# A change to a kernel

A Trainium2 kernel in Tile. Each change is traced through the code before it is run; then its result is given, and at the end why.

## The inputs

From the reference program:

~~~python
D_MODEL = 1024
BATCH = 1
SEQ = 512
DEPTH = 1
GRID_W = 64
HEAD_DIM = 64
NA_HEADS = 8
NA_KH_MAX = 8
NA_KW = 16
NA_QBLK = 16
NA_BAND = 2 * NA_KW
NA_W = NA_HEADS * HEAD_DIM
GQA_HEADS = 8
GQA_KV_HEADS = 2
GQA_QBLK = 128
ROPE_THETA = 10000.0
GQA_Q_W = GQA_HEADS * HEAD_DIM
GQA_KV_W = GQA_KV_HEADS * HEAD_DIM
MEM_TOKENS = 256
MEM_HEADS = 4
MEM_HEAD_DIM = 128
MEM_W = MEM_HEADS * MEM_HEAD_DIM
N_BRANCH = 3
BRANCH_WIDTH = 512
GATE_W = N_BRANCH * D_MODEL
IN_W = 3 * NA_W + GQA_Q_W + 2 * GQA_KV_W + MEM_W + GATE_W
N_EXPERTS = 16
EC_CAPACITY_FACTOR = 2
D_FF_EXPERT = 1024
LN_EPS = 1e-5
RMS_EPS = 1e-6
DN_ALPHA = (2 * DEPTH) ** 0.25
DN_BETA = (8 * DEPTH) ** -0.25
NEG_INF = -1e30
kernel_name = "hybrid_natten_gqa_mem_ec_moe_deepnorm"
_drawn_inputs = setup_inputs
def setup_inputs(seed: int = 0) -> dict:
    key = jax.random.key(seed)
    ks = jax.random.split(key, 20)
    def nrm(k, shape, scale):
        return jax.random.normal(k, shape, jnp.float32) * scale
    return {
        "x": nrm(ks[0], (BATCH, SEQ, D_MODEL), 1.0),
        "mem": nrm(ks[1], (BATCH, MEM_TOKENS, D_MODEL), 1.0),
        "w_in": nrm(ks[2], (DEPTH, D_MODEL, IN_W), D_MODEL ** -0.5),
        "b_gate": nrm(ks[3], (DEPTH, GATE_W), 0.1),
        "na_rpb": nrm(ks[4], (DEPTH, NA_HEADS, 2 * NA_KH_MAX - 1, 2 * NA_KW - 1), 0.05),
        "gqa_q_gain": 1.0 + nrm(ks[5], (DEPTH, HEAD_DIM), 0.1),
        "gqa_k_gain": 1.0 + nrm(ks[6], (DEPTH, HEAD_DIM), 0.1),
        "w_mem_kv": nrm(ks[7], (DEPTH, D_MODEL, 2 * MEM_W), D_MODEL ** -0.5),
        "w_branch": nrm(ks[8], (DEPTH, N_BRANCH, BRANCH_WIDTH, D_MODEL), BRANCH_WIDTH ** -0.5),
        "w_out": nrm(ks[9], (DEPTH, D_MODEL, D_MODEL), D_MODEL ** -0.5 * DN_BETA),
        "ln1_g": 1.0 + nrm(ks[10], (DEPTH, D_MODEL), 0.1),
        "ln1_b": nrm(ks[11], (DEPTH, D_MODEL), 0.02),
        "w_router": nrm(ks[12], (DEPTH, D_MODEL, N_EXPERTS), D_MODEL ** -0.5),
        "w_gate_up": nrm(ks[13], (DEPTH, N_EXPERTS, D_MODEL, 2 * D_FF_EXPERT), D_MODEL ** -0.5),
        "w_down": nrm(ks[14], (DEPTH, N_EXPERTS, D_FF_EXPERT, D_MODEL), D_FF_EXPERT ** -0.5 * DN_BETA),
        "ln2_g": 1.0 + nrm(ks[15], (DEPTH, D_MODEL), 0.1),
        "ln2_b": nrm(ks[16], (DEPTH, D_MODEL), 0.02),
    }
def setup_inputs(seed=0):
    import zlib
    import numpy as np
    out = dict(_drawn_inputs(seed))
    spreads = {}
    factors = {'b_gate': 8.0,
     'na_rpb': 26.693,
     'gqa_q_gain': 8.0,
     'gqa_k_gain': 8.0,
     'ln1_b': 2.799,
     'ln2_b': 2.869}
    for name, (base, spread) in spreads.items():
        noise = np.random.default_rng([zlib.crc32(name.encode()), seed]).standard_normal(out[name].shape)
        drawn = base * np.exp(spread * noise) if base else spread * noise
        out[name] = __import__('jax').numpy.asarray(drawn.astype(out[name].dtype))
    for name, factor in factors.items():
        out[name] = (out[name] * factor).astype(out[name].dtype)
    return out
~~~

## The kernel

This version passes the check below. Parts that the changes do not touch are left out, as marked.

~~~python
import math
from contextlib import ExitStack
import concourse.bass as bass
import concourse.tile as tile
from concourse import mybir
from concourse.masks import make_identity
from concourse._compat import with_exitstack
F32 = mybir.dt.float32
F32R = mybir.dt.float32r
F16 = mybir.dt.float16
I32 = mybir.dt.int32
AF = mybir.ActivationFunctionType
# ... lines 13 to 15 left out
P = 128
D = 1024
S = 512
KD = 8
NT = 4
NEXP = 16
CAP = 64
# ... lines 23 to 33 left out
STAY = ("Ma", "Mb", "hi", "t", "tmp", "oh", "lo", "G1a", "G1b")
# ... lines 35 to 38 left out
LAST_ROWS = "bf"
# ... lines 40 to 47 left out
def expert_order():
    order = []
    for e in range(NEXP):
# ... lines 51 to 54 left out
        order += [("gu", e, k) for k in range(lead, KD)]
# ... lines 56 to 82 left out
def layer_kernel(ctx: ExitStack, tc: tile.TileContext, xt, xn, first0, wu, bgate, rpb, gains, wrt,
# ... lines 84 to 89 left out
    cp = ctx.enter_context(tc.tile_pool(name="cp", bufs=1))
# ... lines 91 to 93 left out
    mp = mixers.enter_context(tc.tile_pool(name="mp", bufs=1, reuse_waits="tile"))
    ps = ctx.enter_context(tc.tile_pool(name="ps", bufs=1, space=PSUM))
    ctx.enter_context(tc.manual_schedule())
    def R(tag, shape, name, dt=F32, bufs=None):
        return pools.get(tag, rp if tag in STAY else mp).tile(shape, dt, name=name, tag=tag, bufs=bufs)
# ... lines 99 to 101 left out
    PS_BUFS = {"mm": 3, "S0": 1, "S1": 1, "T0": 1, "T1": 1, "Y": 1}
# ... lines 103 to 113 left out
    def RH(tag, name, dt=F32R):
        return Halves(*(R(tag + c, [P, 4, S], name + c, dt) for c in "ab"))
    turn = {"S": 0, "T": 0}
    def PB(tag, name, shape=(P, 512), ix=None):
        if tag in turn:
            if ix is None:
                ix = turn[tag]
                turn[tag] = 1 - ix
            tag += str(ix)
        return ps.tile(list(shape), F32, name=name, tag=tag, bufs=PS_BUFS[tag])
    def small(shape, name, dt=F32, bufs=2):
        return sp.tile(shape, dt, name=name, tag=name, bufs=bufs)
    def hi_lo(hi, lo, src):
        nc.scalar.copy(hi, src)
        nc.vector.tensor_tensor(lo, src, hi.bitcast(F32), op=ALU.subtract)
# ... lines 129 to 144 left out
    def hi_tile(i):
        return R(("hi", "hiB", "hi3")[i % 3], [P, 1024], f"whi{i}", F32R)
    class Stream:
# ... lines 148 to 167 left out
        def _split(self):
# ... lines 169 to 172 left out
            if i in HOMES:
                both = R(HOMES[i], [P, 2, 1024], f"whl{i}", F32R)
                hi, lo = both[:, 0], both[:, 1]
            else:
                hi = hi_tile(i)
                lo = lo_tile(i)
            hi_lo(hi, lo, raw)
            self.hl[i] = (hi, lo)
# ... lines 181 to 196 left out
    after = {}
    ws = Stream()
    fr = [R(t, [P, 2, 768], f"first{j}") for j, t in enumerate(("A2", "Ma"))]
    fh = [R(t, [P, 2, 768], f"firsth{j}", F32R) for j, t in enumerate(("A3", "E0"))]
    fl = [R(t, [P, 2, 768], f"firstl{j}", F32R) for j, t in enumerate(("A4", "Mb"))]
# ... lines 202 to 212 left out
    xr = [R("A0", [P, 4, S], "xr0"), R("A1", [P, 4, S], "xr1")]
# ... lines 214 to 246 left out
    table = cp.tile([P, CAP + 48], F32, name="iota_t")
    iota_t, minus_half = table[:, :CAP], table[:, CAP:CAP + NT]
    nc.gpsimd.memset(minus_half, -0.5)
    nc.sync.dma_start(iota_t, iota)
    lnT = cp.tile([P, 5, KD], F32, name="lnT")
    nc.sync.dma_start(lnT[:, :2], lnt)
    gT = cp.tile([P, KD], F32, name="gT")
    nc.gpsimd.tensor_scalar(gT, lnT[:, 0], 1.0 / X_SCALE, None, op0=ALU.mult)
    def t_piece(acc, whi, wlo, rh, rl, nk):
        for k in range(nk):
            w_h, w_l = whi(k), wlo(k)
            nc.tensor.matmul(acc, w_h, rh[:, k], start=(k == 0), stop=False)
            nc.tensor.matmul(acc, w_h, rl[:, k], start=False, stop=False)
            nc.tensor.matmul(acc, w_l, rh[:, k], start=False, stop=(k == nk - 1))
    def t_unit(acc, u, rh, rl):
        h = u[0].rearrange("p (k c) -> p k c", k=KD)
        lo = u[1].rearrange("p (k c) -> p k c", k=KD)
        t_piece(acc, lambda k: h[:, k], lambda k: lo[:, k], rh, rl, KD)
    def n_chunk(acc, us, ah, al, m, hooks={}):
        c = slice(m * P, (m + 1) * P)
        for k in range(KD):
# ... lines 268 to 272 left out
            nc.tensor.matmul(acc, al[:, k, c], h, start=False, stop=(k == KD - 1))
    def first_unit(acc):
        for i in range(4):
            ks = (2 * i, 2 * i + 1)
            for k in ks:
                nc.tensor.matmul(acc, first_part(fh, k, 512, P), memh[:, k], start=(k == 0), stop=False)
            for k in ks:
                nc.tensor.matmul(acc, first_part(fh, k, 512, P), meml[:, k], start=False, stop=False)
                nc.tensor.matmul(acc, first_part(fl, k, 512, P), memh[:, k], start=False, stop=(k == KD - 1))
# ... lines 282 to 285 left out
    def g_mem():
# ... lines 287 to 290 left out
        qm = [R(t, [P, 4, S], f"qmT{t}", F32R) for t in ("A2", "Ma")]
        ST.update(mkT=mk, mv=mv, qmT=qm)
        def k_item(h):
            u, = ws.take()
            ws.prefetch()
            acc = PB("mm", f"mk{h}")
# ... lines 297 to 304 left out
        def q_item(h):
            u, = ws.take()
            ws.prefetch()
            acc = PB("mm", f"qm{h}")
            t_unit(acc, u, xh, xl)
            yield
            nc.scalar.activation(qm[0][:, h], acc, AF.Copy, scale=1.0 / math.sqrt(128.0))
            nc.vector.scalar_tensor_tensor(qm[1][:, h], acc, 1.0 / math.sqrt(128.0), qm[0][:, h].bitcast(F32),
                                           op0=ALU.mult, op1=ALU.subtract)
        def v_item(q):
            us = ws.take(2)
            for m in range(2):
                acc = PB("mm", f"mv{q}{m}")
# ... lines 318 to 332 left out
    def rope_stages(q, zs, nh, which):
# ... lines 334 to 347 left out
        def s3():
            nc.vector.tensor_tensor(z, z, rs[:, :, None].to_broadcast([P, n, 64]), op=ALU.mult)
            nc.vector.tensor_tensor(z, z, gain_t[:, which, None, :].to_broadcast([P, n, 64]), op=ALU.mult)
        def s4(part):
# ... lines 352 to 355 left out
            cb = csn_t[:, :, 0, None, :].to_broadcast([P, NT, nh, 32])
            sb = csn_t[:, :, 1, None, :].to_broadcast([P, NT, nh, 32])
            if part == 0:
# ... lines 359 to 361 left out
            else:
                for i, op in enumerate((ALU.subtract, ALU.add)):
                    nc.vector.tensor_tensor(d2[:, :, :, :, i], t2[:, :, :, :, i], u2[:, :, :, :, i], op=op)
        s4a, s4b = (lambda: s4(0)), (lambda: s4(1))
        def heads_T(pair):
            tp = PB("mm", f"rT{q}{pair}", (P, NT, P))
# ... lines 368 to 394 left out
    def g_gqa():
        kk = R("A7", [P, 4, S], "kk", F32R)
        b1t = R("B1", [P, 2, 1024], "vgt")
        vg = b1t[:, 0, :512].rearrange("p (m f) -> p m f", m=NT)
        ST.update(khh=kk[:, 0:2], klo=kk[:, 2:4], vg=vg, qs=(R("A4", [P, 4, S], "qs0", F32R), R("A8", [P, 4, S], "qs1", F32R)),
                  rope=(R("VS", [P, 1024], "ropesq"), b1t[:, 1]), zr=R("B0", [P, 2, 1024], "ropeout"))
        for q in range(3):
            us = ws.take(2)
            zs = ST["A5" if q % 2 else "A6"][:, 1, :512 if q == 0 else 1024].rearrange("p (m c) -> p m c", m=NT)
            for m in range(NT):
                acc = PB("mm", f"gq{q}{m}")
# ... lines 406 to 414 left out
    def g_na_v():
        v = R("B0", [P, NT, S], "v_na")
        ST["v_na"] = v
        us = ws.take(4)
        for m in range(NT):
            acc = PB("mm", f"nv{m}")
            c = slice(m * P, (m + 1) * P)
            for k in range(KD):
# ... lines 423 to 425 left out
                nc.tensor.matmul(acc, xl[:, k, c], h, start=False, stop=(k == KD - 1))
# ... lines 427 to 431 left out
        vs = R("VS", [P, 3, S], "v_shift")
# ... lines 433 to 435 left out
    def gate_piece(g, j, dst):
        u, = ws.take()
        ws.prefetch()
        acc = PB("mm", f"gate{g}{j}")
        t_unit(acc, u, xh, xl)
        return lambda: nc.scalar.activation(dst, acc, AF.Tanh, bias=bg_t[:, g * 8 + j:g * 8 + j + 1], scale=0.5)
    def proj_piece(u, jj, yh, yl, nm):
        acc = PB("mm", nm)
# ... lines 444 to 447 left out
    def g_branch(g, first, pre=None):
        if first:
            ST["macc"] = RH("M", "macc", F32)
        macc = ST["macc"]
        for jp in range(4):
            th = []
            for jj in range(2):
                t = hm[:, :S] if jj else R("t", [P, S], f"th{g}{jp}{jj}")
# ... lines 456 to 461 left out
            for jj in range(2):
# ... lines 463 to 465 left out
                if first:
                    nc.vector.scalar_tensor_tensor(macc[:, j], th[jj], 1.0, acc, op0=ALU.add, op1=ALU.mult)
                else:
                    tmp = R("tmp", [P, S], f"tm{g}{j}", bufs=2)
# ... lines 470 to 473 left out
    def g_na_qk(hp):
        if hp == 0:
            ST["nqk"] = R("A0", [P, 4, S], "nqk", F32R)
            ST["nklo"] = R("A1", [P, 2, S], "nklo", F32R)
        st, klo = ST["nqk"], ST["nklo"]
        for i in range(2):
            u, = ws.take()
            ws.prefetch()
            acc = PB("mm", f"nqk{hp}{i}")
            t_unit(acc, u, xh, xl)
            yield
            for h in range(2):
# ... lines 486 to 488 left out
                if i == 0:
                    q = st[:, h]
                    nc.scalar.activation(q[hb:hb + 64], src, AF.Copy, scale=0.125)
# ... lines 492 to 499 left out
    def g_na_gates():
        sg = [R("A4", [P, 4, S], "sg0"), R("A7", [P, 4, S], "sg1")]
# ... lines 502 to 511 left out
    class MemUnit:
# ... lines 513 to 515 left out
        def S(self):
            self.s = PB("S", f"ms{self.hp}{self.m}", (P, 2, 256))
# ... lines 518 to 524 left out
        def soft(self):
# ... lines 526 to 529 left out
            for h in range(2):
                nc.scalar.activation(self.p[:, h], self.s[:, h], AF.Exp, bias=nm[:, h:h + 1],
# ... lines 532 to 552 left out
    class GqaUnit:
# ... lines 554 to 556 left out
        def S(self):
            self.s = []
            for h in range(2):
# ... lines 560 to 562 left out
                s = PB("S", f"gs{self.hp}{self.m}{h}")
# ... lines 564 to 566 left out
        def soft(self):
# ... lines 568 to 570 left out
            for h in range(2):
                nc.vector.tensor_reduce(nm[:, h:h + 1], self.s[h], axis=AX.X, op=ALU.max, negate=True)
                nc.scalar.activation(self.p[:, h], self.s[h], AF.Exp, bias=nm[:, h:h + 1],
# ... lines 574 to 587 left out
        def PV(self, group):
            self.y = PB("Y", f"gy{self.hp}{self.m}")
            kvh = self.hp // 2
            for j, u in enumerate(group):
# ... lines 592 to 601 left out
    def na_bias(hp):
# ... lines 603 to 610 left out
        for ty in range(3):
            for h in range(2):
                nc.gpsimd.tensor_tensor(
                    bm[:, h, ty].rearrange("p (b r c) -> p r b c", b=4, r=8),
                    bf[:, h, :, 16 - 8 * ty:48 - 8 * ty].rearrange("p r (b c) -> p r b c", b=4),
                    mask_t[:, ty, None, :].to_broadcast([P, 8, 32]).rearrange("p r (b c) -> p r b c", b=4),
                    op=ALU.add)
        ST[f"bm{hp}"] = bm
    class NaUnit:
# ... lines 620 to 624 left out
        def S(self):
            self.s = [PB("S", f"ns{self.id}{h}", (P, 2, 256)) for h in range(2)]
# ... lines 627 to 634 left out
        def soft(self):
# ... lines 636 to 639 left out
            for h in range(2):
                nc.vector.tensor_tensor(self.p[:, h], self.s[h], bm[:, h, self.cp2:self.cp2 + 2], op=ALU.add)
                nc.vector.tensor_reduce(nm[:, h], self.p[:, h], axis=AX.X, op=ALU.max, negate=True)
                for i in range(2):
                    nc.scalar.activation(self.p[:, h, i], self.p[:, h, i], AF.Exp, bias=nm[:, h, i:i + 1],
# ... lines 645 to 682 left out
    class Attn:
        def __init__(self):
            self.units = []
            self.last = None
# ... lines 687 to 689 left out
        def step(self):
            u = self.units.pop(0) if self.units else None
            a, b = self.last, self.ready
# ... lines 693 to 696 left out
            if u:
                u.S()
# ... lines 699 to 715 left out
            self.last = u
# ... lines 717 to 730 left out
    class Ring:
# ... lines 732 to 743 left out
        def group(self, groups, limit):
            self.limit = limit
            self.pairs = {t: (f"W{PAIRS.index(g[:2])}", 2048 * len(g), 2048 * j) for g in groups for j, t in enumerate(g)}
# ... lines 747 to 760 left out
        def load(self):
# ... lines 762 to 768 left out
            if parted:
                t = [R(g, [P, D], f"{name}_{j}") for j, g in enumerate(PAIRED[tags[0]])]
# ... lines 771 to 778 left out
            for j, tag in enumerate(tags):
# ... lines 780 to 799 left out
    ST["y2"] = (R("A0", [P, 4, S], "ymh", F32R), R("A1", [P, 4, S], "yml", F32R))
    at.add([MemUnit(hp, m) for hp in range(2) for m in range(NT)])
# ... lines 802 to 804 left out
    ST["y1"] = (R("A2", [P, 4, S], "ygh", F32R), R("A3", [P, 4, S], "ygl", F32R))
    at.add([GqaUnit(hp, m) for hp in range(4) for m in range(NT)])
# ... lines 807 to 811 left out
    at.add([NaUnit(0, i) for i in range(2)])
    dump("vg", ST["vg"]); dump("v_na", ST["v_na"])
    dump("ygh", ST["y1"][0].bitcast(F32))
    ST["y0"] = (R("A5", [P, 4, S], "ynh", F32R), R("A6", [P, 4, S], "ynl", F32R))
# ... lines 816 to 824 left out
    aff, pos = (cp.tile([P, NT, NEXP], F32, name=n) for n in ("aff", "pos"))
# ... lines 826 to 848 left out
    def router_scale():
        nc.vector.tensor_reduce(fold, ident.rearrange("p (j e) -> p e j", e=32)[:, :NEXP], axis=AX.X, op=ALU.add)
        for i, w in enumerate((wg_t, wb_t)):
            nc.vector.tensor_tensor(w, wr_t, lnT[:, i, :, None].to_broadcast([P, KD, NEXP]), op=ALU.mult)
            nc.vector.tensor_reduce(wsum[:, i], w.rearrange("p k e -> p e k"), axis=AX.X, op=ALU.add)
    def router_sums():
        wps.append(PB("mm", "wps")[:, :2 * NEXP])
        nc.tensor.matmul(wps[0], ones_f, wsum.rearrange("p a e -> p (a e)"), start=True, stop=True)
    def router_centre():
        nc.vector.tensor_copy(rb, wps[0][:, NEXP:])
        nc.vector.scalar_tensor_tensor(wg_g[:, :, :NEXP], wps[0][:, None, :NEXP].to_broadcast([P, KD, NEXP]), -1.0 / D, wg_t,
# ... lines 860 to 865 left out
    mhl = [R(t, [P, 2, KD, P], f"mhl{m}", F32R) for m, t in enumerate(("G0a", "G0b", "G1a", "G1b"))]
    macc = ST["macc"]
    def g_na_proj():
        for jp in range(4):
            u, = ws.take()
            ws.prefetch()
            for jj in range(2):
# ... lines 873 to 875 left out
                tmp = R("tmp", [P, S], f"tm0{j}", bufs=2)
# ... lines 877 to 882 left out
    tri_t = R("oh", [P, 3, P], "tri_t", F16)
# ... lines 884 to 890 left out
    for i, f in enumerate((lambda: load_x1(0), lambda: load_x1(1), lambda: ring.more(8), lambda: ring.more(9),
# ... lines 892 to 910 left out
    lgT.update({(m, 4): rt[:, r:r + 2].rearrange("p a b -> p (a b)") for m, r in enumerate((0, 2, 12))})
    def r_groups(m, k0):
        gp = PB("mm", f"lgt{m}{k0}")[:, :P]
# ... lines 914 to 916 left out
    def r_fold(m):
        LG[m] = PB("mm", f"lg{m}")
        for k0 in (0, 4):
            nc.tensor.matmul(LG[m][:, :NEXP], lgT[m, k0], fold, start=(k0 == 0), stop=(k0 == 4))
    def r_rest(m, k0, n):
        if k0 == 4:
            LG[m] = PB("mm", f"lg{m}")
# ... lines 924 to 930 left out
    def row_scale(ms, nq):
        c = slice(ms[0], ms[-1] + 1)
        for m in ms:
# ... lines 934 to 938 left out
    def affinity(ms):
        ex = {m: LG[m][:, NEXP:2 * NEXP] for m in ms}
        for m in ms:
            nc.vector.scalar_tensor_tensor(lgA[:, m], LG.pop(m)[:, :NEXP], rs_y[:, m:m + 1], rb, op0=ALU.mult,
                                           op1=ALU.add)
        c = slice(ms[0], ms[-1] + 1)
        nc.vector.tensor_reduce(nmx[:, c], lgA[:, c], axis=AX.X, op=ALU.max, negate=True)
        for m in ms:
            nc.scalar.activation(ex[m], lgA[:, m], AF.Exp, bias=nmx[:, m:m + 1], accum_out=sme[:, m:m + 1])
        yield
        nc.vector.reciprocal(rce[:, c], sme[:, c])
        for m in ms:
            nc.vector.scalar_tensor_tensor(aff[:, m], ex[m], rce[:, m:m + 1], ones_f[:, :NEXP], op0=ALU.mult, op1=ALU.mult)
        yield
    def r_back(m):
# ... lines 954 to 956 left out
        ap = PB("T" if m == 2 else "mm", f"ap{m}")
# ... lines 958 to 960 left out
    def norm_cols(ms):
        c = slice(ms[0], ms[-1] + 1)
        nc.gpsimd.tensor_scalar(r13[:, c], rs_y[:, c], X_SCALE, None, op0=ALU.mult)
        for m in ms:
            nc.gpsimd.tensor_scalar(nb_t[:, m:m + 1], mvs[:, m, 0:1], r13[:, m:m + 1], -1.0, op0=ALU.mult, op1=ALU.mult)
    def parts(mp):
        t = X1[mp].bitcast(F16)
        return t[:, :, :D], t[:, :, D:]
    def part(i, m):
        return parts(m // 2)[i][:, m % 2]
    normed = {}
    COLS = [slice(h * 512, h * 512 + 512) for h in range(2)]
    def x1_norm(m):
        scaled = dict(bias=nb_t[:, m:m + 1], scale=r13[:, m:m + 1])
        if m == NT - 1:
            normed[m] = n = [R("tmp", [P, 512], f"xn{m}{h}", bufs=2) for h in range(2)]
            for t, c in zip(n, COLS):
                nc.scalar.activation(t, x1(m)[:, c], AF.Identity, **scaled)
            for t, c in zip(n, COLS):
                nc.scalar.copy(part(0, m)[:, c], t)
        else:
            whole = R("hm" if m < 2 else "hiB", [P, D], f"xn{m}")
            normed[m] = [whole[:, c] for c in COLS]
            nc.scalar.activation(whole, x1(m), AF.Identity, **scaled)
            nc.scalar.copy(part(0, m), whole)
    def x1_low(m):
        for t, c in zip(normed.pop(m), COLS):
            nc.gpsimd.tensor_tensor(part(1, m)[:, c], t, part(0, m)[:, c], op=ALU.subtract)
    def wo_part(acc, m, u, kp, c, n, hooks={}):
        h, lo = (x.rearrange("p (k c) -> p k c", k=2) for x in u)
        for k in range(2):
            kk = 2 * kp + k
            hooks.get(kk, lambda: None)()
            nc.tensor.matmul(acc, mhl[m][:, 0, kk], h[:, k, c:c + n], start=(kk == 0), stop=False)
            nc.tensor.matmul(acc, mhl[m][:, 0, kk], lo[:, k, c:c + n], start=False, stop=False)
            nc.tensor.matmul(acc, mhl[m][:, 1, kk], h[:, k, c:c + n], start=False, stop=(kk == KD - 1))
    accs = [PB(("mm", "mm", "mm", "Y")[m], f"wo{m}") for m in range(NT)]
    for kp in range(4):
        u, = ws.take()
        ws.prefetch(2)
        for m in range(NT):
            wo_part(accs[m], m, u, kp, 0, 512)
            if kp == 3:
                wo_evac(m, accs[m], 0, 512, 0)
                if m == 3:
                    r_groups(0, 0)
                    r_groups(1, 0)
                if m:
                    r_transpose(m - 1, 0)
    us = ws.take(2)
    ws.prefetch(2)
    us += ws.take(2)
    ring.upto(N_EARLY + 6)
    def w_rest(m, c, n, q, hooks={}):
        acc = PB("S", f"woc{m}{c}")
        for kp in range(4):
            wo_part(acc[:, :n], m, us[kp], kp, c, n, hooks)
        wo_evac(m, acc, 512 + c, n, q)
    def rounds(src, lead, dst, back):
        for r in range(8):
            win = src[:, lead - 8 * (r + 1) if lead else 0:]
            b = 56 - 8 * r if back else 8 * r
            t = fresh[:, b:b + 8] if back and r == 0 else dst[:, b:b + 8]
            old = fresh[:, 56:] if lead and r == 0 else win
            nc.vector.max(out=t, in_=old)
            yield
            if r < 7:
                nc.vector.match_replace(out=win, in_to_replace=t, in_values=old, imm_value=-1.0)
                yield
    def steps(*gens):
        for g in gens:
            next(g, None)
    def all_of(g):
        for _ in g:
            pass
    def keep_warm(n, bank="T"):
        warm2 = PB(bank, "warm2")
        for _ in range(n):
            nc.tensor.matmul(warm2[:, :P], ident, ident, start=True, stop=True)
    w_rest(0, 0, 512, 1, {2: lambda: r_transpose(3, 0), 5: then(lambda: r_groups(2, 0), lambda: r_groups(3, 0))})
    w_rest(1, 0, 512, 1, {2: lambda: r_transpose(0, 4)})
    all_of(row_scale((0, 1), 2))
    norm_cols((0, 1))
    fresh = PB("Y", "fresh")[:48, :192]
    nc.scalar.copy(fresh, a23)
    w_rest(2, 0, 512, 1, {1: lambda: r_transpose(1, 4), 3: then(lambda: r_groups(0, 4), lambda: r_groups(1, 4)),
                          4: then(lambda: r_fold(0), lambda: r_fold(1), lambda: all_of(affinity((0, 1))), lambda: x1_norm(0), lambda: x1_low(0)),
                          7: then(lambda: r_back(0), lambda: r_back(1))})
    seg = rounds(a01, 0, a23[:, 0:64], True)
    all_of(row_scale((2,), 2))
    norm_cols((2,))
    steps(*[seg] * 6)
    w_rest(3, 0, 256, 1, {2: lambda: r_transpose(2, 4), 6: then(lambda: r_groups(2, 4), lambda: x1_norm(1))})
    f2 = affinity((2,))
    def third():
        r_fold(2)
        steps(f2, seg, seg, f2, seg, seg, seg)
    w_rest(3, 256, 256, 2, {1: third, 4: lambda: r_transpose(3, 4, 2)})
    r_rest(3, 4, 2)
    r_transpose(3, 6, 2)
    r_back(2)
    r_rest(3, 6, 2)
    keep_warm(5)
    all_of(row_scale((3,), 3))
    steps(seg)
    f3 = affinity((3,))
    steps(f3, seg, f3)
    r_back(3)
    all_of(seg)
    norm_cols((3,))
    rl = R("t", [P, 6, NT * NEXP], "rl")
    msk = rl[:, 0].bitcast(F16).rearrange("p (m a e) -> p m a e", m=NT, a=2)
# ... lines 1073 to 1078 stand in the diff
        x1_low(m)
    aff3 = cp.tile([P, NT, NEXP, 3], F16, name="aff3")
    def split_aff():
        both = rl[:, 4:6].rearrange("p a (m e) -> p a m e", m=NT)
        a, b = both[:, 0], both[:, 1]
        nc.gpsimd.tensor_scalar(a, aff, A_SCALE, None, op0=ALU.mult)
        nc.scalar.copy(aff3[:, :, :, 0], a)
        nc.gpsimd.tensor_tensor(b, a, aff3[:, :, :, 0], op=ALU.subtract)
        nc.scalar.copy(aff3[:, :, :, 1], b)
        nc.gpsimd.tensor_tensor(aff3[:, :, :, 2], b, aff3[:, :, :, 1], op=ALU.subtract)
    keep_warm(29)
    mixers.close()
    singles = ExitStack()
    mp = singles.enter_context(tc.tile_pool(name="np", bufs=1, reuse_waits="tile"))
    for t in PLACES:
        R(t, [P, 2048], f"next{t}")
    ring.whole = True
    ring.upto(len(RING))
    dump("aff", aff)
    all_of(rounds(a23, 64, top, False))
    rev = PB("S", "rev")[:NEXP, :64]
    nc.scalar.copy(rev, top[32:48, ::-1])
    nc.vector.scalar_tensor_tensor(rev, rev, 1.0, top[:NEXP], op0=ALU.mult, op1=ALU.max)
    cut = small([NEXP, 1], "cut", bufs=1)
# ... lines 1103 to 1123 stand in the diff
        nc.vector.tensor_tensor(pos[:, :, e], cnt[:, :, 0, e], cnt[:, :, 1, e], op=ALU.add)
    positions(slice(0, 2))
    split_aff()
    id16 = cp.tile([P, P], F16, name="id16")
    nc.scalar.copy(id16, ident)
    dump("pos", pos)
    OH, XS, GW = {}, {}, {}
    E = NEXP - 1
    late = small([P, 64], "rp16", bufs=1)
    late_used = [0]
    def late_small(n, dt=F32):
        at_ = late_used[0]
        late_used[0] += n
        assert late_used[0] <= 64
        t = late[:, at_:at_ + n]
        return t if dt == F32 else t.bitcast(dt)
    def onehot(pr):
        if pr == E // 2:
            last = R(LAST_ROWS, [P, 2, KD, P], "xslast")
            XS[pr] = last[:, 0]
            OH[pr] = oh = last[:, 1, :NT // 2].rearrange("p a b -> p (a b)").bitcast(F16).rearrange("p (m s) -> p m s", m=NT)
        else:
            OH[pr] = oh = R("oh", [P, NT, P], f"oh{pr}", F16)
        for m in range(NT):
            nc.vector.tensor_tensor(oh[:, m].rearrange("p (e s) -> p e s", e=2),
# ... lines 1149 to 1154 stand in the diff
            XS[pr] = R("hi", [P, KD, P], f"xs{pr}")
        xs = XS[pr]
        g = PB({3: "S", 4: "T"}.get(f, "mm"), f"ga{pr}{f}", ix=int(pr == 0))[:, :P]
        for m in range(NT):
            for i in range(2):
                for r in SIDES if pr == 0 else (slice(0, P),):
                    nc.tensor.matmul(g[r], part(i, m)[:, f * P + r.start:f * P + r.stop], oh[:, m],
                                     start=(i == 0 and m == 0), stop=(i == 1 and m == NT - 1))
        if f % 2:
            nc.scalar.activation(xs[:, f], g, AF.Identity, bias=lnT[:, 1, f:f + 1], scale=gT[:, f:f + 1])
        else:
            nc.vector.tensor_scalar(xs[:, f], g, gT[:, f:f + 1], lnT[:, 1, f:f + 1], op0=ALU.mult, op1=ALU.add)
    def gather_gates(pr):
        oh = OH[pr]
        GW[pr] = gw = small([P, 2], "gw", bufs=2)
        gp = PB("Y", f"gw{pr}")[:, :6]
        for m in range(NT):
            for r in SIDES if pr == 0 else (slice(0, P),):
                nc.tensor.matmul(gp[r], oh[:, m, r], aff3[:, m, 2 * pr:2 * pr + 2].rearrange("p e a -> p (e a)"),
                                 start=(m == 0), stop=(m == NT - 1))
        for j in range(2):
            for b in (0, 64):
                nc.vector.tensor_reduce(gw[b:b + 64, j:j + 1], gp[j * 64:j * 64 + 64, 3 * j:3 * j + 3], axis=AX.X, op=ALU.add)
        nc.vector.tensor_scalar(gw, gw, 0.5 / A_SCALE, None, op0=ALU.mult)
    def gather(pr):
        for f in range(KD):
# ... lines 1181 to 1187 stand in the diff
        def half(k, w, b):
            xs = XS[pr][:, k, i * CAP:(i + 1) * CAP]
            for hf in range(2):
                nc.tensor.matmul(GU[e][b][hf * 64:hf * 64 + 64], xs, w[b][:, hf * 512:hf * 512 + 512],
                                 start=(k == 0), stop=(k == KD - 1))
        if e == NEXP - 1 and len(ks) > 1:
            ws_ = [ring.get("gu", e, k) for k in ks]
            for b in range(2):
                for k, w in zip(ks, ws_):
                    half(k, w, b)
            for k in ks:
                ring.done("gu", e, k)
# ... lines 1200 to 1206 stand in the diff
        g, u = GU.pop(e)
        HT[e] = th = R("t", [P, 512], f"h{e}")
        nc.scalar.activation(th, g, AF.Tanh, scale=0.5)
        nc.vector.scalar_tensor_tensor(th, th, 1.0, g, op0=ALU.add, op1=ALU.mult)
        for c in (slice(0, 256), slice(256, 512)) if e == NEXP - 1 else (slice(0, 512),):
            nc.vector.scalar_tensor_tensor(th[:, c], th[:, c], GW[e // 2][:, e % 2:e % 2 + 1], u[:, c], op0=ALU.mult,
                                           op1=ALU.mult)
    def h_transpose(e):
        h = HT[e]
        tp = PB("mm", f"ht{e}", (P, 4, P))
        for c in range(4):
            nc.tensor.transpose(tp[:, c], h[:, c * P:(c + 1) * P], ident)
        t = R("tmp", [P, 4, P], f"hT{e}", bufs=2)
        HT[e] = t
        nc.vector.tensor_copy(t, tp)
    def half_transpose(h, t, i):
        tp = PB("mm", f"htl{i}", (P, 4, P))
        for c in range(2 * i, 2 * i + 2):
            nc.tensor.transpose(tp[:, c], h[:, c * P:(c + 1) * P], ident)
        nc.scalar.copy(t[:, 2 * i:2 * i + 2], tp[:, 2 * i:2 * i + 2])
    def products(e, ys, first, hooks={}):
        hT = HT.pop(e)
        for k in range(4):
            w = ring.get("dn", e, k)
            for j in range(2):
                hooks.get((k, j), lambda: None)()
                hf, c = divmod(2 * k + j, 4)
                for o in range(2):
                    nc.tensor.matmul(ys[o][o * 64:o * 64 + 64], hT[:, c, hf * 64:hf * 64 + 64],
                                     w[j][:, o * 512:(o + 1) * 512],
                                     start=(first and k == 0 and j == 0), stop=(k == 3 and j == 1))
            ring.done("dn", e, k)
    def down(e, hooks={}):
        y = PB("Y", f"y{e}")
        products(e, (y, y), True, hooks)
        pr, ep = divmod(e, 2)
        if ep == 0:
            both = R("lo", [P, 2, D], f"y{pr}", F32R)
            YP[pr] = (both[:, 0], both[:, 1])
        yh, yl = YP[pr]
        r = slice(ep * 64, ep * 64 + 64)
        for o in range(2):
            c = slice(o * 512, (o + 1) * 512)
            hi_lo(yh[r, c], yl[r, c], y[o * 64:o * 64 + 64])
    GT = {}
    def slots_T(pr, other):
        gp = PB("S", f"gT{pr}", (P, NT, P), ix=other)
        for m in range(NT):
            nc.tensor.matmul(gp[:, m], OH[pr][:, m], id16, start=True, stop=True)
        g = R("tmp", [P, NT, P], f"GT{pr}", F32R, bufs=2)
        GT[pr] = g
        nc.scalar.copy(g, gp)
    ACC = {}
    def acc_of(m):
        if m // 2 not in ACC:
            ACC[m // 2] = R("G1a" if m < 2 else "G1b", [P, 2, D], f"acc{m // 2}")
        return ACC[m // 2][:, m % 2]
    def ln_row(row, h, nm, bank="mm", ix=None):
        bc = PB(bank, nm, ix=ix)
        for j in range(4):
            r = 8 * row + 4 * h + j
            nc.tensor.matmul(bc[:, j * P:(j + 1) * P], id32[:, r:r + 1].to_broadcast([64, P]), lnhl, start=True, stop=True)
        return bc
    class Residual:
        def __init__(self):
            self.row = {}
        def rows(self, i, banks=(("mm", None), ("mm", None))):
            for h, (bank, ix) in enumerate(banks):
                self.row[i, h] = ln_row(i, h, f"r1{i}{h}", bank, ix)[:, None, :].to_broadcast([P, 2, 512])
        def part(self, mp, h):
            acc_of(2 * mp)
            return ACC[mp][:, :, h * 512:(h + 1) * 512]
        def add(self, h):
            c = slice(h * 512, (h + 1) * 512)
            for mp in range(2):
                hi, lo = parts(mp)
                nc.vector.tensor_tensor(self.part(mp, h), hi[:, :, c], lo[:, :, c], op=ALU.add)
        def scale(self, h):
            for mp in range(2):
                a = self.part(mp, h)
                nc.vector.scalar_tensor_tensor(a, a, DN_ALPHA / X_SCALE, self.row[0, h], op0=ALU.mult, op1=ALU.mult)
        def shift(self, h):
            for mp in range(2):
                a = self.part(mp, h)
                nc.vector.scalar_tensor_tensor(a, self.row[1, h], DN_ALPHA, a, op0=ALU.mult, op1=ALU.add)
        def finish(self):
            self.rows(0, (("S", 1), ("T", 1)))
            self.rows(1)
            for f in (self.scale, self.shift):
                f(0)
                f(1)
    def combine(pr, other, banks={3: "S", 4: "T"}):
        yh, yl = YP.pop(pr)
        g = GT.pop(pr)
        for i in range(2 * NT):
            m, o = divmod(i, 2)
            c = slice(o * 512, (o + 1) * 512)
            tag = banks.get(i, "mm")
# ... lines 1305 to 1310 left out
    def table_rows(i):
        if i == 0:
            row, tab = (R(t, [P, 2, D], f"last{t}") for t in ("Ma", "Mb"))
# ... lines 1314 to 1322 left out
    def last_tables():
# ... lines 1324 to 1330 left out
        nc.vector.scalar_tensor_tensor(junk, ST["pair"][:, :64], 1.0, iota_t, op0=ALU.mult, op1=ALU.mult, accum_out=low)
# ... lines 1332 to 1339 left out
    def last_own():
        own, half, base = OH[E // 2][:, :, CAP:], ST["half"], ST["base"]
        nc.vector.tensor_copy(ST["pick"], own)
        code = late_small(2, F16)
# ... lines 1344 to 1346 left out
        at = PB("S", "rowat", ix=1)
# ... lines 1348 to 1352 left out
    class Rows:
        def __init__(self):
            self.sums, self.sq = (late_small(2 * NT).rearrange("p (o m) -> p o m", o=2) for _ in range(2))
            self.nm, self.v, self.y = (late_small(NT) for _ in range(3))
        def slots(self):
            gp = PB("T", "gTe", (P, NT, P), ix=0)
            own = OH[E // 2][:, :, :CAP]
            for m in range(NT):
                for r, _ in HALVES:
                    nc.tensor.matmul(gp[r, m], own[:, m], id16, start=True, stop=True)
            nc.scalar.copy(self.g, gp)
        def match(self):
            oh, prev = OH[E // 2], OH[E // 2 - 1]
            self.mp = mp = PB("mm", "same")[:, :2 * CAP]
            for m in range(NT):
                nc.tensor.matmul(mp[:, CAP:], prev[:, m], oh[:, m, CAP:], start=(m == 0), stop=False)
        def match_own(self):
            oh, mp = OH[E // 2], self.mp
            own = R(OWN_ROWS, [P, 2 * D], "GTe", F32R)
            self.g = own[:, :NT * P].rearrange("p (m s) -> p m s", m=NT)
            self.same, self.same6 = (own[:, NT * P + i * 3 * CAP:NT * P + (i + 1) * 3 * CAP] for i in range(2))
            for r, _ in HALVES:
                for m in range(NT):
                    nc.tensor.matmul(mp[r, :CAP], oh[:, m, :CAP], oh[:, m, CAP:], start=False, stop=(m == NT - 1))
            self.spread_match(self.same, mp[:, :CAP])
            self.spread_match(self.same6, mp[:, CAP:])
        def spread_match(self, t, mp):
            nc.scalar.copy(t[:, CAP:2 * CAP], mp)
            for i in (0, 2):
                nc.gpsimd.tensor_scalar(t[:, i * CAP:(i + 1) * CAP], iota_t, 0.0, None, op0=ALU.mult)
        def add_match(self, t, ys):
            for y in ys:
                for o, (_, c) in enumerate(HALVES):
                    nc.tensor.matmul(ST["fin"], t[:, (1 - o) * CAP:(3 - o) * CAP], y[:, c], start=False, stop=False)
        def down(self):
            ys = PB("Y", f"y{E - 1}a"), PB("T", f"y{E - 1}b", ix=0)
            self.yy = R("lo", [P, 2, D], "ye", F32R)[:, 0]
            products(E - 1, ys, True)
            for (r, c), y in zip(HALVES, ys):
                hi_lo(self.yy[0:64, c], self.yy[64:128, c], y[r])
        def combine(self, m):
            for o, (_, c) in enumerate(HALVES):
                cb = PB("T" if m % 2 and o else "mm", f"cbe{m}{o}", ix=0)
                nc.tensor.matmul(cb, self.g[:, m], self.yy[:, c], start=True, stop=True)
                a = acc_of(m)[:, c]
                nc.vector.scalar_tensor_tensor(a, a, 1.0, cb, op0=ALU.mult, op1=ALU.add, accum_out=self.sums[:, o, m:m + 1])
            nm = self.nm[:, m:m + 1]
            nc.vector.tensor_scalar(nm, self.sums[:, 0, m:m + 1], self.sums[:, 1, m:m + 1], -1.0 / D, op0=ALU.add, op1=ALU.mult)
            for o, (_, c) in enumerate(HALVES):
                nc.scalar.activation(ST["junk"], acc_of(m)[:, c], AF.Square, bias=nm, accum_out=self.sq[:, o, m:m + 1])
        def take(self, m):
            for r, c in HALVES:
                nc.tensor.matmul(ST["fin"][r], ST["pick"][:, m], acc_of(m)[:, c], start=(m == 0), stop=False)
        def centre(self, m):
            x = acc_of(m)
            nc.vector.scalar_tensor_tensor(x, x, self.nm[:, m:m + 1], ST["g2"], op0=ALU.add, op1=ALU.mult)
        def spread(self):
            nc.vector.tensor_tensor(self.v, self.sq[:, 0], self.sq[:, 1], op=ALU.add)
            nc.vector.tensor_scalar(self.v, self.v, 1.0 / D, LN_EPS, op0=ALU.mult, op1=ALU.add)
            rsqrt_pool(self.y, self.v)
        def finish(self, m):
            x = acc_of(m)
            nc.vector.scalar_tensor_tensor(x, x, self.y[:, m:m + 1], ST["b2"], op0=ALU.mult, op1=ALU.add)
            nc.sync.dma_start(out[:, m], x)
    def last_rows(h, hT):
        fin = ST["fin"]
        t, d = PB("T", "lastst", ix=0)[:, :2], PB("Y", "lastd")[:, :1]
        nc.tensor.matmul(t, ST["pair"], ST["eps2"], start=True, stop=False)
        products(E, (fin, fin), False, {(0, 1): lambda: half_transpose(h, hT, 1)})
        st, mv = late_small(6), late_small(2)
        v, y = (late_small(1) for _ in range(2))
        x = R("t", [P, 512], "lastx")
        nc.vector.bn_stats(st, fin)
        nc.vector.bn_aggr(mv, st)
        nc.tensor.matmul(d, ST["diff"], mv[:, 0:1], start=True, stop=True)
        nc.tensor.matmul(t, ST["pair"], mv, start=False, stop=True)
        nc.vector.tensor_scalar(v, d, d, t[:, 1:2], op0=ALU.mult, op1=ALU.add)
        rsqrt_pool(y, v)
        nc.vector.scalar_tensor_tensor(x, fin, t[:, 0:1], ST["gB"], op0=ALU.subtract, op1=ALU.mult)
        nc.vector.scalar_tensor_tensor(x, x, y, ST["bB"], op0=ALU.mult, op1=ALU.add)
# ... lines 1433 to 1453 stand in the diff
                if k == 3:
                    h_transpose(e - 1)
                    if odd:
                        if e > 1:
                            combine((e - 3) // 2, 1 - odd)
                        slots_T(e // 2, 1 - odd)
                    if e == 12:
                        table_rows(1)
                        steps(own)
                    if e == 13:
                        rows.match()
                        rows.match_own()
                        rows.slots()
                gate_up(e, (k,))
                if e == 2 and 0 < k < 3:
                    res.add(k - 1)
                if e == 12 and k == 0:
                    last_tables()
                    own = last_own()
                    steps(own)
            if odd and e < NEXP - 3:
                onehot(e // 2 + 1)
            if e == NEXP - 5:
                ends.close()
                lp = ctx.enter_context(tc.tile_pool(name="lq", bufs=1, reuse_waits="tile"))
                pools.update({OWN_ROWS: lp, LAST_ROWS: lp})
                for t in (OWN_ROWS, LAST_ROWS):
                    R(t, [P, 2048], f"home{t}")
                onehot(E // 2)
            down(e - 1, {(2, 0): res.finish} if e == 2 else {})
            if e == 4:
                wide.close()
                mp = ctx.enter_context(tc.tile_pool(name="qp", bufs=1, reuse_waits="tile"))
                ring.group(QUADS, len(ring.order))
            for k in range(4, KD):
                if (e, k) == (2, 6):
                    singles.close()
                    wide = ExitStack()
                    mp = wide.enter_context(tc.tile_pool(name="wp", bufs=1, reuse_waits="tile"))
                    ring.group(PAIRS, N_PAIR)
                gate_up(e, (k,))
        elif e == NEXP - 2:
            gate_up(e, (0,))
            ST["fin"] = PB("S", "fin", ix=1)
            rows.take(0)
            gate_up(e, (1,))
            h_transpose(e - 1)
            rows.take(1)
            gate_up(e, (2,))
            down(e - 1)
            rows.take(2)
            gate_up(e, (3,))
            rows.take(3)
            gate_up(e, (4,))
            ys = YP[e // 2 - 1]
            combine(e // 2 - 1, 1, {3: "Y", 4: "T"})
            gate_up(e, (5, 6, 7))
        else:
            gate_up(e, (0,))
            h_transpose(e - 1)
            rows.add_match(rows.same6, ys)
            rows.down()
            gate_up(e, (1,))
            for m in (0, 2):
                rows.combine(m)
                rows.combine(m + 1)
                gate_up(e, (m + 2,))
                rows.centre(m)
                gate_up(e, (m + 3,))
                rows.centre(m + 1)
            gate_up(e, (6, 7))
        act_h(e)
        if e % 2 and e < NEXP - 3:
            gather(e // 2 + 1)
            if e == NEXP - 5:
                gather(E // 2)
                table_rows(0)
    rows.add_match(rows.same, (rows.yy,))
    keep_warm(1, "mm")
    h_last, HT[E] = HT[E], R("tmp", [P, 4, P], f"hT{E}", bufs=2)
    hT_last = HT[E]
    half_transpose(h_last, hT_last, 0)
    keep_warm(1, "mm")
# ... lines 1537 to 1644 left out
~~~

## The check

Each version is built for the chip and then run in the instruction-level simulator with its race detector on. The run must end, and the outputs must be finite and agree with the reference within bounds. A version can fail by a data race, a semaphore race, a deadlock, NaN or inf, wrong values, a read of memory that it has not written, or a refusal by the build. The simulator fills memory that was never written with NaN and refuses most reads of bytes that still belong to an earlier tile. Tile gives a tile its slot at its first write; tiles of one tag take their slots in the order in which the code first writes them, while other ready work may be reordered; a deadlock over slots is found when the kernel is built.

## Change 1, to the kernel above

~~~diff
--- before.py
+++ after.py
@@ -1073,6 +1073,8 @@
     ones_h = rl[:, 1].bitcast(F16)
     cnt = rl[:, 2:4].rearrange("p a (m e) -> p m a e", m=NT)
     nc.gpsimd.memset(ones_h, 1.0)
+    zero_h = rl[:, 2].bitcast(F16)
+    nc.gpsimd.memset(zero_h, 0.0)
     x1_low(1)
     for m in (2, 3):
         x1_norm(m)
@@ -1103,21 +1105,21 @@
     nc.vector.tensor_reduce(cut, rev, axis=AX.X, op=ALU.min)
     thp = PB("S", "thp")
     nc.tensor.matmul(thp[:, :NEXP], cut.to_broadcast([NEXP, P]), ident[:NEXP, :NEXP], start=True, stop=True)
+    cnp = PB("S", "cnp", (P, NT, 2, NEXP))
+    nc.tensor.matmul(cnp.rearrange("p m a e -> p (m a e)"), ones_h, zero_h, start=True, stop=False)
     keep_warm(2)
     thb = thp[:, None, :NEXP].to_broadcast([P, NT, NEXP])
     nc.vector.tensor_tensor(msk[:, :, 0], aff, thb, op=ALU.is_gt)
     nc.vector.tensor_tensor(msk[:, :, 1], aff, thb, op=ALU.is_equal)
-    cnp = PB("S", "cnp", (P, NT, 2, NEXP))
-    def count(a, b, block, first=False):
+    for k in range(NT):
+        nc.tensor.matmul(cnp[:, :, 1], ones_h, msk[:, k, 0][:, None, :].to_broadcast([P, NT, NEXP]), start=False, stop=False)
+    def count(a, b, block, last=False):
         nc.tensor.matmul(a.rearrange("p m a e -> p (m a e)"), tri_t[:, block], b.rearrange("p m a e -> p (m a e)"),
-                         start=first, stop=False)
-    count(cnp, msk, 0, True)
+                         start=False, stop=last)
     for d in range(1, NT):
         count(cnp[:, d:], msk[:, :NT - d], 1)
         count(cnp[:, :NT - d], msk[:, d:], 2)
-    for k in range(NT):
-        nc.tensor.matmul(cnp[:, :, 1], ones_h, msk[:, k, 0][:, None, :].to_broadcast([P, NT, NEXP]), start=False,
-                         stop=(k == NT - 1))
+    count(cnp, msk, 0, True)
     keep_warm(3)
     def positions(e):
         nc.vector.tensor_tensor(cnt[:, :, :, e], cnp[:, :, :, e], msk[:, :, :, e], op=ALU.mult)
@@ -1149,6 +1151,17 @@
                                     iota_t[:, None, :CAP].to_broadcast([P, 2, CAP]),
                                     pos[:, m, 2 * pr:2 * pr + 2, None].to_broadcast([P, 2, CAP]), op=ALU.is_equal)
     SIDES = (slice(0, 64), slice(64, 128))
+    def first_onehot(i, ms):
+        for m in ms:
+            nc.vector.tensor_tensor(OH[0][:, m, SIDES[i]], iota_t, pos[:, m, i:i + 1].to_broadcast([P, CAP]), op=ALU.is_equal)
+    def first_gather(i):
+        g = PB("mm", f"ga00{i}")[:, :CAP]
+        for m in range(NT):
+            for a in range(2):
+                for r in SIDES:
+                    nc.tensor.matmul(g[r], part(a, m)[:, r], OH[0][:, m, SIDES[i]], start=(a == 0 and m == 0),
+                                     stop=(a == 1 and m == NT - 1))
+        return g
     def gather_block(pr, f):
         oh = OH[pr]
         if pr not in XS:
@@ -1181,7 +1194,7 @@
             gather_block(pr, f)
         gather_gates(pr)
     GU, HT, YP = {}, {}, {}
-    def gate_up(e, ks):
+    def gate_up(e, ks, hook=lambda: None):
         pr, i = divmod(e, 2)
         if ks[0] == 0:
             GU[e] = tuple(PB(t, f"{n}{e}", ix=0 if e == NEXP - 1 and t == "S" else e % 2) for t, n in (("S", "g"), ("T", "u")))
@@ -1200,7 +1213,9 @@
             return
         for k in ks:
             w = ring.get("gu", e, k)
-            for b in (1, 0) if (e, k) == (NEXP - 1, 0) else (0, 1):
+            for i, b in enumerate((1, 0) if (e, k) == (NEXP - 1, 0) else (0, 1)):
+                if i:
+                    hook()
                 half(k, w, b)
             ring.done("gu", e, k)
     def act_h(e):
@@ -1433,21 +1448,27 @@
         nc.gpsimd.indirect_dma_start(out.rearrange("p m (h n) -> (p m h) n", h=2),
                                      bass.IndirectOffsetOnAxis(ap=ST["rowat"], axis=0), x, None,
                                      bounds_check=2 * S - 1, oob_is_err=False)
-    onehot(0)
-    gather_block(0, 0)
+    OH[0] = R("oh", [P, NT, P], "oh0", F16)
+    XS[0] = R("hi", [P, KD, P], "xs0")
+    first_onehot(0, range(NT))
+    g = first_gather(0)
+    first_onehot(1, (0, 1))
+    nc.vector.tensor_scalar(XS[0][:, 0, :CAP], g, gT[:, 0:1], lnT[:, 1, 0:1], op0=ALU.mult, op1=ALU.add)
+    first_onehot(1, (2, 3))
     positions(slice(2, NEXP))
-    gather_block(0, 1)
     own = iter(())
     res = Residual()
     rows = Rows()
     for e in range(NEXP):
         if e == 0:
             for k in range(KD):
-                gate_up(0, (k,))
+                gate_up(0, (k,), (lambda: gather_block(0, 1)) if k == 0 else lambda: None)
                 if k < KD - 2:
                     gather_block(0, k + 2)
                 elif k == KD - 2:
                     gather_gates(0)
+                    g = first_gather(1)
+                    nc.scalar.activation(XS[0][:, 0, CAP:], g, AF.Identity, bias=lnT[:, 1, 0:1], scale=gT[:, 0:1])
         elif e < NEXP - 2:
             odd = e % 2
             for k in range(4):
~~~

### Trace

1. Hunks in order.
- Hunk 1: adds `zero_h = rl[:, 2].bitcast(F16)` and a GpSimd memset to 0.0. It touches tile `rl`, tag `t`.
- Hunk 2: moves `cnp = PB("S", "cnp", ...)` ahead of `keep_warm(2)`. A zero matmul opens the group, the `ones_h` matmuls go ahead of the counts, and `count(cnp, msk, 0, True)` closes it. It touches one S bank.
- Hunk 3: adds `first_onehot` and `first_gather`, touching `OH[0]`, `pos`, one `mm` bank and 64 columns.
- Hunk 4: `gate_up` gains a `hook` parameter.
- Hunk 5: the loop in `gate_up` becomes `for i, b in enumerate(...)`, and the hook runs before the second half.
- Hunk 6: the start sequence makes `OH[0]` (tag `oh`) and `XS[0]` (tag `hi`) by hand and fills `XS[0][:, 0, :CAP]`. `XS[0][:, 0, CAP:]` is filled only at `k == KD - 2`, and `gather_block(0, 1)` moves into the hook of k = 0.

2. Hunk 1, extents. `rl` is [P, 6, 64] fp32. `rl[:, 2]` is 64 fp32 words, so `zero_h` is 128 fp16 values. `cnt` is `rl[:, 2:4]`, so `zero_h` lies on the first half of `cnt`. Does a write to `cnt` destroy the zeros before use? The first `cnt` write stands in `positions`, which also reads `cnp`, and `cnp` is complete only after the zero matmul that reads `zero_h`. Both accesses touch the same bytes of one tile, so they are ordered. `msk` is plane 0, `ones_h` is plane 1 and `split_aff` uses planes 4 and 5, so none overlaps plane 2.

3. Hunk 2, accumulation. The zero matmul has `ones_h` [128, 128] as stationary operand and `zero_h` [128, 128] as moving operand, and the output is 4·2·16 = 128 columns on 128 partitions. With `start=True` it clears the bank's bits, writes 0 and sets the bits on all 128 columns. Every later matmul has `start=False` and so adds, as the Trainium skill's PSUM page states for set bits. The `ones_h` matmuls read only `msk[:, k, 0]`, written by the `is_gt` line above them. The counts for d = 1, 2, 3 and the final block 0 are the same terms as before, and the sums of small integers are exact in any order. The final count carries `stop=True`. The values in `cnp` are unchanged.

4. Hunk 2, bank turn. The order of `PB("S", ...)` calls is still `rev`, `thp`, `cnp`, so `cnp` takes the bank that `rev` had. The last reader of `rev` is the reduce into `cut`, and the `thp` matmul needs `cut` and stands before the zero matmul. The `keep_warm` calls here take T banks only. No cycle of waits arises here.

5. Hunk 3, `first_onehot(0, range(4))`. Output `OH[0][:, m, 0:64]` is fp16 [P, 64]; inputs are `iota_t` [P, 64] and `pos[:, m, 0:1]` broadcast to [P, 64]. All lie in SBUF from partition 0, so they are legal for VectorE. `pos` columns 0 and 1 are written by `positions(slice(0, 2))` beforehand. `first_onehot(1, ...)` covers columns 64 to 127 for m = 0, 1 and then 2, 3. All of `OH[0]` is therefore written before `gather_block(0, 1)`.

6. Hunk 3, `first_gather(0)`. For m = 0..3, a = 0, 1 and r = 0:64, 64:128, it computes `g[r]` from `part(a, m)[:, r]` and `OH[0][:, m, 0:64]`. Each r opens its own quadrants with `start` at a = 0, m = 0 and closes at a = 1, m = 3. This equals the left 64 columns of the old f = 0 block. The `tensor_scalar` then writes `XS[0][:, 0, 0:64]`, the first write of `xs0`. Nothing has written `XS[0][:, 0, 64:128]` at this point.

7. Hunks 4 and 6, slots. The hook's `gather_block(0, 1)` finds `0 in XS`, so it makes no second tile, and it takes an `mm` bank of three. It writes `xs[:, 1]`, all 128 columns. The S and T banks of `GU[0]` are ix 0, while f = 3 and f = 4 use ix 1. No conflict is visible.

8. Hunk 5, by hand. The function begins `pr, i = divmod(e, 2)`. Its inner function reads `xs = XS[pr][:, k, i * CAP:(i + 1) * CAP]`. That `i` is the variable of the enclosing `gate_up`, looked up when `half` is called. Does the new loop variable collide with it? The new line is `for i, b in enumerate(...)` in the same function, so it rebinds that very `i`. There is no other `i` in `half`, and neither an argument nor a default shields it.

9. First trip: e = 0, ks = (0,). `divmod` gives pr = 0, i = 0. The early-return branch needs e = 15 and so is not taken. The loop's first pass has i = 0, b = 0, and `half(0, w, 0)` reads `XS[0][:, 0, 0:64]`, which is written. The second pass has i = 1, b = 1. The hook runs and writes `XS[0][:, 1, :]`. Then `half(0, w, 1)` reads `XS[0][:, 0, 64:128]`.

10. Who has written those bytes? Only `nc.scalar.activation(XS[0][:, 0, CAP:], g, ...)` does, and it stands in the `k == KD - 2` branch, six trips later. The first trip therefore reads 64 fp32 columns that `xs0` has never written. The `hi` slot earlier held other tiles of that tag, from `hi_tile`, so the bytes are an earlier tile's or unwritten. A write later in program order cannot supply an earlier read.

11. Other trips, for what would follow. Middle trip e = 0, k = 3: block 3 is gathered at k = 1, so the bytes are written, but the up product uses expert 1's rows for expert 0. For odd e below 15, b = 0 uses i = 0, so the gate product takes the even expert's rows. At e = 15, k = 0 the order (1, 0) gives i = 0 to b = 1. Those are finite wrong values, met after the read in step 10.

12. Hunk 6, remainder. `first_gather(1)` at k = 6 and its ScalarE evacuation into `XS[0][:, 0, 64:]` come before expert 1's first use, so the plan itself was sound had `half` kept its own slice index.

13. Weighing. The masks, zero opening, one-hot halves and bank turns close. The rebound `i` is certain on every schedule. Its first effect is the read of unwritten columns of `xs0` at expert 0, k = 0, ahead of any comparison with the reference. The forecast is a refused read of memory that this tile never wrote, with swapped expert rows as the fault behind it.

Verdict before the run: it reads memory that it has not written, or goes out of bounds (chance of passing: 2 in 100).

### Result

The version read memory that it had not written, or went out of bounds.

~~~text
RuntimeError: Attempt to read data for sbuf tensor xs0_4641 (id: 340) accessed memory that's potentially conflicting with
  - whi72_4184 (line 98, id: 307)
~~~

## Trying a fix

Steps 8 to 10 found this fault. The message's `xs0_4641` is the tile `XS[0]`, whose columns 64 to 127 of block 0 are read too early; `whi72_4184` is the earlier tile of `hi`. The repair must leave the slice index `i` unbound by the loop.

~~~diff
--- before.py
+++ after.py
@@ -1214,6 +1214,6 @@
         for k in ks:
             w = ring.get("gu", e, k)
-            for i, b in enumerate((1, 0) if (e, k) == (NEXP - 1, 0) else (0, 1)):
-                if i:
+            for turn_, b in enumerate((1, 0) if (e, k) == (NEXP - 1, 0) else (0, 1)):
+                if turn_:
                     hook()
                 half(k, w, b)
~~~

With its own loop name, `half` keeps the `i` of `divmod`, so both products of expert 0 read columns 0 to 63, written before the loop. The right columns arrive at k = 6, ahead of expert 1. The hook fills block 1 before k = 1. The patch adds no tile or instruction. What remains open is a fault hidden so far in the split gather or the reordered counts, whose bank order and sums appear sound. Chance of passing: 88 in 100.

The patched version passed the check.

The pass confirms that giving the loop counter its own name removes the refused read and that the split gather and reordered counts agree with the reference; the patched version was not run on a chip. It cures the fault and gives up nothing of the change. No run tested a hunk alone. The forecast's "columns 0 to 63, written before the loop" holds for block 0 only: the hook and `gather_block(0, k + 2)` write the others inside it.

## Why change 1 failed

The deciding rule is that a nested function looks up a name of its enclosing function when it is called, as the code shows; that the simulator refuses most reads of bytes still held by an earlier tile comes from the check. Before the change, the loop bound only `b`, so `i` stayed `e % 2`, and `gather_block(0, 0)` had filled both halves of block 0. A chip would be harmed: by the code, stale weights would enter expert 0's up product at k = 0, and wrong rows would enter one of the two products in its later trips and in most of those of later experts (not run).

The trace in hindsight. The forecast was right, by the real cause. Steps 8 to 10 decided it and hold. Step 10 left open whether the bytes were unwritten or an earlier tile's; the message settles it as the latter. The swapped rows of step 11 were not reached in the failing run. Steps 3 to 7 and 12, on the count order, bank turns and split one-hot, are borne out by the patched version's pass, in the simulator only. The body of `lo_tile` was not needed.

To carry over. When a loop counter or any other new binding of a name is added inside a function that holds a nested function, check whether the nested function reads that name late, as `half` reads `i`, and rerun its slice with the new values.
